# A change to a kernel

A Trainium2 kernel in raw Bass. Each change is traced through the code before it is run; then its result is given, and at the end why.

## The inputs

From the reference program:

~~~python
D_MODEL = 1024
BATCH = 1
SEQ = 256
DEPTH = 2
N_BRANCH = 4
ROPE_THETA = 500000.0
NORM_EPS = 1e-6
NEG_INF = -1e30
QBLOCK = 128
MAX_POS_OFFSET = 1024
A_GROUPS = 4
A_GROUP_DIM = 64
A_WIDTH = A_GROUPS * A_GROUP_DIM
A_CHUNK = 128
B_HEADS = 4
B_HEAD_DIM = 64
B_WIDTH = B_HEADS * B_HEAD_DIM
B_ROT_DIM = B_HEAD_DIM // 4
MOBA_BLOCK = 256
MOBA_TOPK = 3
MOBA_QCHUNK = 64
C_HEADS = 4
C_Q_RANK = 192
C_KV_RANK = 128
C_NOPE_DIM = 64
C_ROPE_DIM = 32
C_V_DIM = 64
C_QK_DIM = C_NOPE_DIM + C_ROPE_DIM
C_WIDTH = C_HEADS * C_V_DIM
D_WIDTH = 256
D_CONV = 31
FFN_DIM = 2816
N_EXPERTS = 8
TOP_K = 2
EXPERT_DIM = 1408
EXPERT_ROWS = 512
N_DENSE = (DEPTH + 1) // 2
N_MOE = DEPTH // 2
GATE_COLS = N_BRANCH * D_MODEL
A_COLS = 2 * A_WIDTH
B_COLS = 3 * B_WIDTH
C_COLS = C_Q_RANK + C_KV_RANK + C_ROPE_DIM
D_COLS = 2 * D_WIDTH
IN_COLS = GATE_COLS + A_COLS + B_COLS + C_COLS + D_COLS
kernel_name = 'hybrid_gated_gmlp_moba_mla_conv_moe_trunk'
~~~

The reference program's inputs, by name, type and shape:

~~~text
x: float32 [1, 256, 1024]
positions: int32 [1, 256]
attn_norm: float32 [2, 1024]
ffn_norm: float32 [2, 1024]
w_in: float32 [2, 1024, 6240]
a_ln_g: float32 [2, 256]
a_ln_b: float32 [2, 256]
a_ws: float32 [2, 4, 128, 128]
a_bs: float32 [2, 4, 128]
b_qn: float32 [2, 64]
b_kn: float32 [2, 64]
c_cq_norm: float32 [2, 192]
c_ckv_norm: float32 [2, 128]
c_w_uq: float32 [2, 192, 384]
c_w_ukv: float32 [2, 128, 512]
c_qn: float32 [2, 96]
c_kn: float32 [2, 96]
d_conv_w: float32 [2, 31, 256]
d_conv_b: float32 [2, 256]
d_ln_g: float32 [2, 256]
d_ln_b: float32 [2, 256]
w_branch: float32 [2, 4, 256, 1024]
w_out: float32 [2, 1024, 1024]
ffn_w_gate: float32 [1, 1024, 2816]
ffn_w_up: float32 [1, 1024, 2816]
ffn_w_down: float32 [1, 2816, 1024]
moe_router: float32 [1, 1024, 8]
moe_router_b: float32 [1, 8]
moe_w_gate: float32 [1, 8, 1024, 1408]
moe_w_up: float32 [1, 8, 1024, 1408]
moe_w_down: float32 [1, 8, 1408, 1024]
~~~

## The kernel

This version passes the check below. Parts that the changes do not touch are left out, as marked.

~~~python
from contextlib import ExitStack
import numpy as np
import concourse.bass as bass
from concourse import mybir
F32 = mybir.dt.float32
F32R = mybir.dt.float32r
I32 = mybir.dt.int32
U32 = mybir.dt.uint32
ALU = mybir.AluOpType
ACT = mybir.ActivationFunctionType
AX_X = mybir.AxisListType.X
P = 128
D = 1024
T = 256
# ... lines 15 to 18 left out
BW = 256
HEADS = 4
HD = 64
B_ROT = 16
CQ, CKV, CR = 192, 128, 32
C_QK = HD + CR
D_CONV = 31
FFN = 2816
NE = 8
EDIM = 1408
GATES = NB * D
REST = 2 * BW + 3 * BW + (CQ + CKV + CR) + 2 * BW
EPS = 1e-6
NEG = -1e30
THETA = 500000.0
A_U, A_V = 0, BW
B_Q, B_K, B_V = 2 * BW, 3 * BW, 4 * BW
C_Q = 5 * BW
C_R = C_Q + CQ + CKV
D_A = C_R + CR
D_G = D_A + BW
PIECE = 2048
# ... lines 41 to 47 stand in the diff
W0 = GATE0 + 3 * STEPS
MIX_PIECES = W0 + 4
PARTS = 6
FSTEP = 256
FSTEPS = FFN // FSTEP
FFN_BASE = MIX_PIECES
MOE_BASE = 2 * MIX_PIECES + 3 * FSTEPS
ESTEPS = [512, 512, 384]
ES = len(ESTEPS)
PASS_PIECES = 18
SLOTS = 128
PASSES = 12
OFFSET = -MOE_BASE % RING
def gate_piece(j):
    return GATE0 + 3 * j
def branch_piece(j):
    return GATE0 + 3 * j + 2
def piece_half(s):
    if s < GATE0:
        return 2 * CHUNKS[s // 2][1]
    return HALF // 2 if s < W0 and (s - GATE0) % 3 == 2 else HALF
def h_bank(k, m, g):
# ... lines 70 to 89 left out
def build_trunk(nc, a, out):
    with ExitStack() as ctx:
# ... lines 92 to 105 left out
        ym = place("ym", [P, MT, D])
# ... lines 107 to 132 left out
        prj = place("prj", [P, MT, REST])
# ... lines 134 to 138 left out
        zpad = place("zpad", [P, 2, D_CONV - 1 + T])
# ... lines 140 to 143 left out
        cw = place("cw", [P, 2, D_CONV])
# ... lines 145 to 147 left out
        cwr = place("cwr", [P, BW])
# ... lines 149 to 151 left out
        again = place("again", [P, 2, BW])
# ... lines 153 to 203 left out
        ysq = ym[:, :, :].rearrange("p m d -> p (m d)")
        cn = scr1[:, 0:MT * 320].rearrange("p (m c) -> p m c", m=MT)
        kc = scr1[:, 0:MT * HEADS * C_QK].rearrange("p (m c) -> p m c", m=MT)
        bank = [ctx.enter_context(nc.psum_tensor(f"bank{i}", [P, 512], F32)) for i in range(8)]
# ... lines 208 to 215 left out
        pool_seq, dve_seq, act_seq = sem("pool_seq"), sem("dve_seq"), sem("act_seq")
# ... lines 217 to 221 left out
        hT_mm, hT_hi, hT_lo = sem("hT_mm"), sem("hT_hi"), sem("hT_lo")
        prj_ev = sem("prj_ev")
        wprep_mm, wprep_ev = sem("wprep_mm"), sem("wprep_ev")
# ... lines 225 to 229 left out
        b_sq, bms, bms_root, bqk_ready = sem("b_sq"), sem("bms"), sem("bms_root"), sem("bqk_ready")
        qT_mm, qT_ev = sem("qT_mm"), sem("qT_ev")
        sc_mm, sc_ev, mx_ready, ex_done, pn_ready = (sem("sc_mm"), sem("sc_ev"), sem("mx_ready"), sem("ex_done"),
# ... lines 233 to 237 left out
        glu_ready, zT_mm = sem("glu_ready"), sem("zT_mm")
# ... lines 239 to 245 left out
        zpad_ready = sem("zpad_ready")
# ... lines 247 to 281 left out
        def split_hi(eng, pc, n=HALF):
            eng.wait_ge(raw_in[pc.slot], pc.landed)
            for hf in range(2):
                if pc.first >= PARTS // 2:
                    eng.wait_ge(w_used, 2 * pc.number + hf + 1 - PARTS)
                nc.scalar.copy(whi[pc.part(hf)][:, 0:n], pc.raw[:, hf * n:(hf + 1) * n]).then_inc(hi_done, 1)
# ... lines 288 to 307 left out
        n_chunk = len(CHUNKS)
        block = ctx.enter_context(nc.Block())
        @block.sync
        def _(sp):
# ... lines 312 to 318 left out
            def mixer_stream(l):
                pcs = mixer_pieces(l)
                w = a['w_in'][l].rearrange("(k p) n -> p k n", p=P)
                for ci, (c0, n) in enumerate(CHUNKS):
                    for part in range(2):
                        fetch(pcs[2 * ci + part], w[:, 4 * part:4 * part + 4, GATES + c0:GATES + c0 + n], 4, n)
# ... lines 325 to 381 left out
        def _(pool):
# ... lines 383 to 391 left out
            def load_params(l):
# ... lines 393 to 399 left out
                row(again[:, 0, :], vec('a_ln_g').to_broadcast([P, BW]))
                row(again[:, 1, :], vec('a_ln_b').to_broadcast([P, BW]))
# ... lines 402 to 406 left out
                row(cwr[0:D_CONV, :], a['d_conv_w'][l])
# ... lines 408 to 415 left out
            nc.gpsimd.memset(mean_w[:, :], 1.0 / BW)
# ... lines 417 to 439 left out
            load_params(1)
            load_gain(2)
            load_gain(3)
        @block.tensor
        def _(pe):
            def transposed_h(k):
                for m in range(MT):
                    for g in range(2):
                        pe.wait_ge(h_ready, 4 * k + 2 * m + g + 1)
                        for j in range(4):
                            last = nc.tensor.transpose(bank[h_bank(k, m, g)][:, P * j:P * (j + 1)],
                                                       hm[:, m, P * (4 * g + j):P * (4 * g + j + 1)], ident[:, :])
                        last.then_inc(hT_mm, 1)
            def prep(l):
                pe.wait_ge(param_in, 16 * N_PARAM * (l + 1))
                pe.wait_ge(hT_lo, 8 * l + 4)
                for g in range(4):
                    nc.tensor.transpose(bank[7][:, P * g:P * (g + 1)], wsr[:, g, :], ident[:, :])
                for c in range(2):
                    last = nc.tensor.transpose(bank[6][:, 32 * c:32 * c + D_CONV], cwr[0:D_CONV, P * c:P * (c + 1)],
                                               ident[0:D_CONV, 0:D_CONV])
# ... lines 461 to 466 stand in the diff
                    nc.tensor.transpose(bank[4][:, 256 + o:256 + o + P], cn[:, m, CQ:CQ + CKV], ident[:, :])
                    last = nc.tensor.transpose(bank[5][0:CQ - P, o:o + P], cn[:, m, P:CQ], ident[:, :])
                last.then_inc(cnT_mm, 1)
            def c_up(l):
                pe.wait_ge(cnT_ev, l + 1)
                pe.wait_ge(wprep_ev, l + 1)
                for m in range(MT):
                    t = slice(P * m, P * (m + 1))
                    nc.tensor.matmul(bank[4 + m][:, 0:384], cT[:, 0, t], uq[:, 0, :], start=True, stop=False)
                    nc.tensor.matmul(bank[4 + m][:, 0:384], cT[0:CQ - P, 2, t], uq[0:CQ - P, 1, :], start=False,
                                     stop=True)
                    last = nc.tensor.matmul(bank[6 + m][:, :], cT[:, 1, t], ukv[:, :], start=True, stop=True)
                last.then_inc(up_mm, 1)
            def c_qkT(l):
                pe.wait_ge(cqk_ready, l + 1)
                pe.wait_ge(az_ev, l + 1)
                pe.wait_ge(o_lo[0], l + 1)
                for w, src in enumerate((ctq, kc)):
                    for hd in range(HEADS):
                        for m in range(MT):
                            b = bank[4 + 2 * w + hd // 2]
# ... lines 488 to 491 left out
            def b_qkT(l):
                pe.wait_ge(bqk_ready, l + 1)
                pe.wait_ge(sc_ev, 8 * l + 4)
                for w in range(2):
                    for c in range(2):
                        for m in range(MT):
                            last = nc.tensor.transpose(bank[4 + w][:, T * c + P * m:T * c + P * (m + 1)],
                                                       prj[:, m, B_Q + BW * w + P * c:B_Q + BW * w + P * (c + 1)],
                                                       ident[:, :])
                    last.then_inc(qT_mm, 1)
            def scores(l, which):
                n = 2 * l + which
                pe.wait_ge(qT_ev, n + 1)
                if which:
                    pe.wait_ge(o_lo[2], l + 1)
                for hd in range(HEADS):
                    if which == 0:
                        q, k = qkT[0:C_QK, 0, hd, :], qkT[0:C_QK, 1, hd, :]
                    else:
                        o = HD * (hd % 2)
                        q = qkT[o:o + HD, 0, hd // 2, :]
                        k = qkT[o:o + HD, 0, 2 + hd // 2, :]
                    nc.tensor.matmul(bank[4 + hd][:, 0:P], q[:, 0:P], k[:, 0:P], start=True, stop=True)
                    nc.tensor.matmul(bank[4 + hd][:, P:384], q[:, P:T], k[:, 0:T], start=True,
                                     stop=True).then_inc(sc_mm, 1)
            def probs_T(l, which):
# ... lines 518 to 524 stand in the diff
                        last = nc.tensor.transpose(bank[4 + hd][:, P * j:P * (j + 1)],
                                                   probs[:, hd, P * j:P * (j + 1)], ident[:, :])
                    last.then_inc(pT_mm, 1)
            def values(l, which):
                n = 2 * l + which
                pe.wait_ge(pT_ev, n + 1)
                for hd in range(HEADS):
                    o = HD * (hd % 2)
                    c = T * (hd // 2)
                    if which == 0:
                        v = [ckv[:, m, 128 * hd + HD:128 * (hd + 1)] for m in range(MT)]
                    else:
                        v = [prj[:, m, B_V + HD * hd:B_V + HD * (hd + 1)] for m in range(MT)]
                    nc.tensor.matmul(bank[4][o:o + HD, c:c + T], v[0], pT[:, hd, 0:T], start=True, stop=False)
                    last = nc.tensor.matmul(bank[4][o:o + HD, c + P:c + T], v[1], pT[:, hd, T:384], start=False,
# ... lines 540 to 550 stand in the diff
                pe.wait_ge(vln_ready, l + 1)
                pe.wait_ge(up_ev, l + 1)
                for m in range(MT):
                    for g in range(4):
                        o = BW * m + HD * g
                        last = nc.tensor.matmul(bank[4][:, o:o + HD], wsT[:, g, :],
                                                prj[:, m, A_V + HD * g:A_V + HD * (g + 1)], start=True, stop=True)
                last.then_inc(az_mm, 1)
            def a_oT(l):
                pe.wait_ge(az_ev, l + 1)
                for c in range(2):
                    for m in range(MT):
                        last = nc.tensor.transpose(bank[6][:, T * c + P * m:T * c + P * (m + 1)],
                                                   prj[:, m, A_U + P * c:A_U + P * (c + 1)], ident[:, :])
                last.then_inc(o_mm[0], 1)
            def d_mean(l, src, ready, done, b):
                pe.wait_ge(ready, l + 1)
                for c in range(2):
                    last = nc.tensor.matmul(bank[b][:, 0:T], mean_w[:, :], src[:, c, :], start=(c == 0),
                                            stop=(c == 1))
                last.then_inc(done, 1)
            def tile_by_tile(pc, k, tokens):
# ... lines 573 to 584 left out
            def mixer(l):
# ... lines 586 to 596 left out
                def branch(j):
# ... lines 598 to 600 left out
                    if j == 0:
                        pe.wait_ge(prj_ev, n_chunk * l + 5)
# ... lines 603 to 611 left out
                def merged_T(g):
                    if g:
                        pe.wait_ge(yT_lo, 4 * l + 2)
                    for m in range(MT):
                        pe.wait_ge(br_ev, 2 * STEPS * l + 2 * (6 + g) + m + 1)
                        for j in range(4):
                            last = nc.tensor.transpose(bank[4 + m][:, P * j:P * (j + 1)],
                                                       ym[:, m, P * (4 * g + j):P * (4 * g + j + 1)], ident[:, :])
                        last.then_inc(yT_mm, 1)
                def out_piece(j):
                    if j == 0:
                        pe.wait_ge(yT_lo, 4 * l + 2)
                        pe.wait_ge(gate_sig, 2 * STEPS * (l + 1))
                    if j == 2:
                        pe.wait_ge(yT_lo, 4 * l + 4)
                    for hf in range(2):
                        wh, wl = w_half(pe, pcs[W0 + j], hf, HALF, D)
                        k = 2 * j + hf
                        for m in range(MT):
                            t = slice(P * m, P * (m + 1))
                            for c in range(2):
                                last = mm3(bank[sum_bank(1, m, c)][:, :], yTh[:, k, t], yTl[:, k, t],
                                           wh[:, 0, 512 * c:512 * (c + 1)], wl[:, 0, 512 * c:512 * (c + 1)],
                                           k == 0, k == KD - 1)
# ... lines 636 to 656 stand in the diff
                    if s == 16:
                        values(l, 0)
                    if s == 17:
                        scores(l, 1)
                    if s == 20:
# ... lines 662 to 670 stand in the diff
                    if s == 34:
                        merged_T(1)
                for ci, (c0, n) in enumerate(CHUNKS):
                    for part in range(2):
                        if ci == 0:
                            pe.wait_ge(hT_lo, 8 * l + 2 * part + 2)
                        if ci >= 2 and part == 0:
                            pe.wait_ge(prj_ev, n_chunk * l + ci - 1)
                        columns(2 * ci + part, part, n, 2 * (ci % 2))
                        small(2 * ci + part)
                for j in range(STEPS):
                    if j == 0:
                        pe.wait_ge(prj_ev, n_chunk * l + 4)
                    else:
                        pe.wait_ge(gate_sig, 2 * STEPS * l + 2 * j)
                    for part in range(2):
                        columns(gate_piece(j) + part, part, 512, 2)
                        small(gate_piece(j) + part)
                    branch(j)
                    small(branch_piece(j))
                for j in range(3):
                    out_piece(j)
# ... lines 693 to 695 left out
            def gate_up(pc, col, n, out_bank, st_h, st_l, tiles, first=False):
                for hf in range(2):
                    if first:
                        pe.wait_ge(hT_lo, 4 + 2 * hf + 2)
# ... lines 700 to 748 left out
            def router():
                pe.wait_ge(hT_lo, 16)
# ... lines 751 to 869 left out
        def _(act_e):
# ... lines 871 to 875 left out
            def square_sum(k, m):
                return nc.scalar.activation(ym[:, m, :], x[:, m, :], ACT.Square, accum_out=ssum[:, m:m + 1])
            def norm_upper(k, m):
                for g in range(2):
                    act_e.wait_ge(hT_mm, 4 * k + 2 * m + g + 1)
                    nc.scalar.copy(hTh[:, 4 * g:4 * g + 4, P * m:P * (m + 1)],
# ... lines 882 to 901 left out
            def attention_exp(l, which, m):
                if m == 0:
                    act_e.wait_ge(mx_ready, 2 * l + which + 1)
                for hd in range(HEADS):
                    seg = probs[:, hd, 0:P] if m == 0 else probs[:, hd, P:384]
                    last = nc.scalar.activation(seg, seg, ACT.Exp, bias=stat[:, 4 * m + hd:4 * m + hd + 1],
                                                accum_out=stat[:, 8 + 4 * m + hd:9 + 4 * m + hd])
                last.then_inc(ex_done, 1)
            def probs_T_ev(l, which):
                n = 2 * l + which
                for hd in range(HEADS):
                    act_e.wait_ge(pT_mm, 4 * n + hd + 1)
                    last = nc.scalar.copy(pT[:, hd, :], bank[4 + hd][:, 0:384])
                last.then_inc(pT_ev, 1)
            def o_upper(l, i, b):
                n = BRANCH_ORDER[i]
                act_e.wait_ge(o_mm[n], l + 1)
                nc.scalar.copy(oTh[:, i, :, :], bank[b][:, :].rearrange("p (c t) -> p c t", t=T)).then_inc(o_hi[n], 1)
            def mixer(l):
                pcs = mixer_pieces(l)
                def chunk_ev(ci):
                    c0, n = CHUNKS[ci]
                    act_e.wait_ge(w_used, 2 * pcs[2 * ci + 1].number + 2)
                    if ci == 0:
# ... lines 926 to 941 stand in the diff
                    act_e.wait_ge(up_mm, l + 1)
                    k4 = kc.rearrange("p m (h c) -> p m h c", h=HEADS)
                    for m in range(MT):
                        kv = bank[6 + m][:, :].rearrange("p (h c) -> p h c", h=HEADS)
                        nc.scalar.copy(ctq[:, m, :], bank[4 + m][:, 0:384])
                        nc.scalar.copy(k4[:, m, :, 0:HD], kv[:, :, 0:HD])
                        nc.scalar.copy(k4[:, m, :, HD:C_QK],
                                       prj[:, m, C_R:C_R + CR].unsqueeze(1).to_broadcast([P, HEADS, CR]))
                    v4 = ckv[:, :, :].rearrange("p m (h c) -> p m h c", h=HEADS)
                    kv = [bank[6 + m][:, :].rearrange("p (h c) -> p h c", h=HEADS) for m in range(MT)]
                    link(nc.scalar.copy(v4[:, 0, :, HD:2 * HD], kv[0][:, :, HD:2 * HD]))
                    nc.scalar.activation(ysq[:, 0:768].rearrange("p (m c) -> p m c", m=MT), ctq[:, :, :], ACT.Square)
                    nc.scalar.activation(ysq[:, 768:1536].rearrange("p (m c) -> p m c", m=MT), kc, ACT.Square)
                    nc.scalar.copy(v4[:, 1, :, HD:2 * HD], kv[1][:, :, HD:2 * HD]).then_inc(up_ev, 1)
                def gate_ev(j):
                    act_e.wait_ge(w_used, 2 * pcs[gate_piece(j) + 1].number + 2)
                    if 2 * STEPS * l + 2 * j - 2 > 0:
                        act_e.wait_ge(br_ev, 2 * STEPS * l + 2 * j - 2)
                    for m in range(MT):
                        nc.scalar.activation(gsig[:, j % 2, m, :], bank[2 + m][:, :], ACT.Sigmoid,
                                             scale=rstd[:, 1, m:m + 1]).then_inc(gate_sig, 1)
                def merged_upper(g):
                    for m in range(MT):
                        act_e.wait_ge(yT_mm, 4 * l + 2 * g + m + 1)
                        nc.scalar.copy(yTh[:, 4 * g:4 * g + 4, P * m:P * (m + 1)],
                                       bank[4 + m][:, :].rearrange("p (k t) -> p k t", t=P)).then_inc(yT_hi, 1)
                for s in range(MIX_PIECES):
                    if s + 2 < MIX_PIECES:
                        split_hi(act_e, pcs[s + 2], piece_half(s + 2))
                    elif s + 2 == MIX_PIECES:
# ... lines 972 to 1009 stand in the diff
                                last = nc.scalar.copy(qkT[0:C_QK, w, 2 * c:2 * c + 2, :],
                                                      bank[4 + 2 * w + c][0:C_QK, :].rearrange("p (h t) -> p h t", t=T))
# ... lines 1012 to 1030 stand in the diff
                        o_upper(l, 1, 4)
                    if s == 18:
                        attention_exp(l, 1, 0)
                    if s == 19:
# ... lines 1035 to 1046 stand in the diff
                        gate_ev((s - GATE0) // 3)
                    if s == 20:
                        probs_T_ev(l, 1)
                    if s == 31:
                        merged_upper(0)
                    if s == W0:
                        merged_upper(1)
            def ffn():
                def sigmoid(i, pu):
                    act_e.wait_ge(w_used, 2 * pu.number + 2)
                    for m in range(MT):
                        nc.scalar.activation(sig[:, m, :], bank[4 + m][:, 0:FSTEP], ACT.Silu,
                                             scale=rstd[:, 1, m:m + 1]).then_inc(sig_ready, 1)
                def turned(i, par):
                    act_e.wait_ge(aT_mm, i + 1)
                    nc.scalar.copy(aTh[par][:, :, :],
                                   bank[6 + par][:, :].rearrange("p (k t) -> p k t", t=T)).then_inc(aT_hi, 1)
                def body(i, par, first, it, per, ahead=True):
                    pu = Piece(first + 1, it, per)
                    split_hi(act_e, pu)
                    split_hi(act_e, Piece(first + 2, it, per))
                    sigmoid(i, pu)
# ... lines 1069 to 1082 left out
            def expert_pass(p, before=None):
# ... lines 1084 to 1086 left out
                def turned(st):
                    act_e.wait_ge(e_aT_mm, ES * p + st + 1)
                    n = ESTEPS[st]
                    nc.scalar.copy(aTh[st % 2][:, :, :].rearrange("p k t -> p (k t)")[:, 0:n],
# ... lines 1091 to 1095 left out
                for j, (kind, st, part) in enumerate(ORDER):
# ... lines 1097 to 1102 left out
                    if kind == "u" and part and st == 0:
                        act_e.wait_ge(pick_mm, p + 1)
                        nc.scalar.copy(pickT[:, :], bank[7][:, 0:T]).then_inc(pickT_ev, 1)
# ... lines 1106 to 1112 left out
            def gathered_upper(q, halves=(0, 1)):
                for g in halves:
                    act_e.wait_ge(gat_mm, 2 * q + g + 1)
                    nc.scalar.copy(xgh[:, 4 * g:4 * g + 4, :],
# ... lines 1117 to 1130 left out
            nc.scalar.copy(wrh[:, :, :], wr[:, :, :]).then_inc(wr_hi, 1)
# ... lines 1132 to 1136 left out
            nc.scalar.copy(lgT[0:NE, :], bank[7][0:NE, 0:T]).then_inc(lgT_ev, 1)
# ... lines 1138 to 1150 left out
        def _(dve):
# ... lines 1152 to 1157 left out
            def lower_hT(k):
                for g in range(2):
                    for m in range(MT):
                        dve.wait_ge(hT_hi, 4 * k + 2 * m + g + 1)
                        o = slice(P * m, P * (m + 1))
                        V.tensor_tensor(hTl[:, 4 * g:4 * g + 4, o],
                                        bank[h_bank(k, m, g)][:, :].rearrange("p (k t) -> p k t", t=P),
                                        hTh[:, 4 * g:4 * g + 4, o].bitcast(F32), ALU.subtract).then_inc(hT_lo, 1)
# ... lines 1166 to 1225 left out
            def prep(l):
# ... lines 1227 to 1229 left out
                V.memset(zpad[:, :, 0:D_CONV - 1], 0.0)
                V.tensor_copy(cw[:, :, :], bank[6][:, 0:64].rearrange("p (c j) -> p c j", c=2)[:, :, 0:D_CONV]
                              ).then_inc(wprep_ev, 1)
            def c_norm_latents(l):
                dve.wait_ge(c_sq, l + 1)
                lat = prj[:, :, C_Q:C_Q + 320]
                sq = scr0[:, 0:640].rearrange("p (m c) -> p m c", m=MT)
                V.tensor_reduce(stat[:, 16:18], sq[:, :, 0:CQ], AX_X, ALU.add)
                V.tensor_reduce(stat[:, 18:20], sq[:, :, CQ:320], AX_X, ALU.add).then_inc(cms, 1)
                dve.wait_ge(cms_root, l + 1)
                link(V.reciprocal(stat[:, 16:20], stat[:, 16:20]))
                dve.wait_ge(param_in, 16 * N_PARAM * (l + 1))
                for m in range(MT):
                    V.scalar_tensor_tensor(out=cn[:, m, 0:CQ], in0=lat[:, m, 0:CQ], scalar=stat[:, 16 + m:17 + m],
                                           in1=cngain[:, 0:CQ], op0=ALU.mult, op1=ALU.mult)
                    last = V.scalar_tensor_tensor(out=cn[:, m, CQ:320], in0=lat[:, m, CQ:320],
                                                  scalar=stat[:, 18 + m:19 + m], in1=cngain[:, CQ:320],
                                                  op0=ALU.mult, op1=ALU.mult)
                last.then_inc(cn_ready, 1)
# ... lines 1249 to 1277 left out
            def b_sum_qk(l):
                dve.wait_ge(b_sq, l + 1)
                sq = ym[:, :, 0:512].rearrange("p m (h c) -> p m h c", h=8)
                V.tensor_reduce(stat[:, 20:36].rearrange("p (m h) -> p m h", m=MT), sq, AX_X,
                                ALU.add).then_inc(bms, 1)
            def b_rotate_qk(l):
                qk = prj[:, :, B_Q:B_Q + 512]
# ... lines 1285 to 1296 left out
            def softmax_start(l, which):
                scale = (C_QK if which == 0 else HD) ** -0.5
                n = 2 * l + which
                for hd in range(HEADS):
                    dve.wait_ge(sc_mm, 4 * n + hd + 1)
                    V.scalar_tensor_tensor(out=probs[:, hd, :], in0=bank[4 + hd][:, 0:384], scalar=scale,
                                           in1=tri384[:, :], op0=ALU.mult, op1=ALU.add).then_inc(sc_ev, 1)
                dve.wait_ge(sc_ev, 4 * n + 4)
                V.tensor_reduce(stat[:, 0:4], probs[:, :, 0:P], AX_X, ALU.max, negate=True)
                V.tensor_reduce(stat[:, 4:8], probs[:, :, P:384], AX_X, ALU.max, negate=True).then_inc(mx_ready, 1)
            def softmax_end(l, which, m):
                dve.wait_ge(ex_done, 2 * (2 * l + which) + m + 1)
                own_sums = stat[:, 8 + 4 * m:12 + 4 * m]
                link(V.reciprocal(own_sums, own_sums))
                seg = probs[:, :, P:384] if m else probs[:, :, 0:P]
                ins = V.tensor_tensor(seg, seg, own_sums.unsqueeze(2).to_broadcast([P, HEADS, T if m else P]), ALU.mult)
                if m:
                    ins.then_inc(pn_ready, 1)
            def o_lower(l, i, b):
                n = BRANCH_ORDER[i]
                dve.wait_ge(o_hi[n], l + 1)
# ... lines 1318 to 1324 stand in the diff
                for m in range(MT):
                    last = V.bn_aggr(stat[:, 40 + 2 * m:42 + 2 * m], stat[:, 46 + 6 * m:52 + 6 * m])
                link(last)
                V.tensor_copy(stat[:, 36:38], stat[:, 40:44:2]).then_inc(ams, 1)
                dve.wait_ge(ams_root, l + 1)
                link(V.reciprocal(stat[:, 38:40], stat[:, 40:44:2]))
                for m in range(MT):
                    v = prj[:, m, A_V:A_V + BW]
                    last = V.tensor_scalar(v, v, stat[:, 36 + m:37 + m], stat[:, 38 + m:39 + m], ALU.subtract, ALU.mult)
                link(last)
                v = prj[:, :, A_V:A_V + BW]
                link(V.tensor_tensor(v, v, again[:, 0, :].unsqueeze(1).to_broadcast([P, MT, BW]), ALU.mult))
                V.tensor_tensor(v, v, again[:, 1, :].unsqueeze(1).to_broadcast([P, MT, BW]),
                                ALU.add).then_inc(vln_ready, 1)
            def a_gate(l):
                dve.wait_ge(az_mm, l + 1)
                z = bank[4][:, :].rearrange("p (m c) -> p m c", m=MT)
                for g in range(4):
                    u = prj[:, :, A_U + HD * g:A_U + HD * (g + 1)]
                    last = V.scalar_tensor_tensor(out=u, in0=z[:, :, HD * g:HD * (g + 1)], scalar=abs_[:, g:g + 1],
# ... lines 1345 to 1356 stand in the diff
                        dve.wait_ge(dve_seq, own[0] - 1)
                    z = zpad[:, c, j:j + T]
                    if j == 0:
                        ins = V.tensor_scalar(dacc[:, c, :], z, cw[:, c, 0:1], dcol[:, 0, c:c + 1], ALU.mult, ALU.add)
                    else:
                        ins = V.scalar_tensor_tensor(out=dacc[:, c, :], in0=z, scalar=cw[:, c, j:j + 1],
                                                     in1=dacc[:, c, :], op0=ALU.mult, op1=ALU.add)
                    own[0] += 1
                    ins.then_inc(dve_seq, 1)
                if first + n == 2 * D_CONV:
                    dve.wait_ge(dve_seq, own[0])
                    V.engine_nop().then_inc(conv_ready, 1)
            def d_center(l):
                dve.wait_ge(dmean_mm, l + 1)
                link(V.tensor_tensor(dxc[:, :, :], dacc[:, :, :],
                                     bank[6][:, 0:T].unsqueeze(1).to_broadcast([P, 2, T]), ALU.subtract))
                V.tensor_tensor(zpad[:, :, 0:T], dxc[:, :, :], dxc[:, :, :], ALU.mult).then_inc(dsq_ready, 1)
            def d_finish(l):
                dve.wait_ge(dms_root, l + 1)
                link(V.reciprocal(dsd, dsd))
                link(V.tensor_tensor(dxc[:, :, :], dxc[:, :, :], dsd.unsqueeze(1).to_broadcast([P, 2, T]), ALU.mult))
                for c in range(2):
                    last = V.tensor_scalar(dxc[:, c, :], dxc[:, c, :], dcol[:, 1, c:c + 1], dcol[:, 2, c:c + 1],
                                           ALU.mult, ALU.add)
                last.then_inc(dlin_ready, 1)
                dve.wait_ge(dsig_ready, l + 1)
                V.tensor_tensor(dacc[:, :, :], dxc[:, :, :], zpad[:, :, 0:T], ALU.mult).then_inc(do_ready, 1)
            def merge(l, j, pc):
                i, c = j // 2, j % 2
                dve.wait_ge(gate_sig, 2 * STEPS * l + 2 * j + 2)
                dve.wait_ge(w_used, 2 * pc.number + 2)
                for m in range(MT):
                    y = ym[:, m, 512 * c:512 * (c + 1)]
                    g = gsig[:, j % 2, m, :]
                    if i == 0:
                        V.tensor_tensor(y, g, bank[m][:, :], ALU.mult).then_inc(br_ev, 1)
                    else:
                        V.tensor_tensor(g, g, bank[m][:, :], ALU.mult).then_inc(dve_seq, 1)
                        own[0] += 1
                if i:
                    for m in range(MT):
                        y = ym[:, m, 512 * c:512 * (c + 1)]
                        dve.wait_ge(dve_seq, own[0] + m + 1 - MT)
                        V.tensor_tensor(y, y, gsig[:, j % 2, m, :], ALU.add).then_inc(br_ev, 1)
            def merged_lower(l, g):
                for m in range(MT):
                    dve.wait_ge(yT_hi, 4 * l + 2 * g + m + 1)
                    o = slice(P * m, P * (m + 1))
                    V.tensor_tensor(yTl[:, 4 * g:4 * g + 4, o], bank[4 + m][:, :].rearrange("p (k t) -> p k t", t=P),
                                    yTh[:, 4 * g:4 * g + 4, o].bitcast(F32), ALU.subtract).then_inc(yT_lo, 1)
# ... lines 1407 to 1438 stand in the diff
                    if s == 14:
                        softmax_end(l, 0, 1)
                    if s == 16:
                        o_lower(l, 1, 4)
# ... lines 1443 to 1448 stand in the diff
                    if s == 21:
# ... lines 1450 to 1462 stand in the diff
                    if s == 31:
                        merged_lower(l, 0)
                    if s == W0:
                        merged_lower(l, 1)
                V.engine_nop().then_inc(layer_done, 1)
            def ffn():
                def gated(i):
                    for m in range(MT):
                        dve.wait_ge(sig_ready, 2 * i + m + 1)
                        ins = V.scalar_tensor_tensor(out=act[:, m, :], in0=bank[4 + m][:, FSTEP:2 * FSTEP],
                                                     scalar=rstd[:, 1, m:m + 1], in1=sig[:, m, :], op0=ALU.mult,
                                                     op1=ALU.mult)
                        if m:
                            ins.then_inc(act_ready, 1)
                def turned(i, par):
                    dve.wait_ge(aT_hi, i + 1)
                    V.tensor_tensor(aTl[par][:, :, :], bank[6 + par][:, :].rearrange("p (k t) -> p k t", t=T),
                                    aTh[par][:, :, :].bitcast(F32), ALU.subtract).then_inc(aT_lo, 1)
                def body(i, par, first, it, per, ahead=True):
                    split_lo(dve, Piece(first + 1, it, per))
                    split_lo(dve, Piece(first + 2, it, per))
# ... lines 1484 to 1666 left out
~~~

## The check

Each version is built for the chip and then run in the instruction-level simulator with its race detector on. The run must end, and the outputs must be finite and agree with the reference within bounds. A version can fail by a data race, a semaphore race, a deadlock, NaN or inf, wrong values, a read of memory that it has not written, or a refusal by the build. The simulator fills memory that was never written with NaN and refuses most reads of bytes that still belong to an earlier tile.

## Change 1, to the kernel above

~~~diff
--- before.py
+++ after.py
@@ -41,7 +41,7 @@
 HALF = PIECE // 2
 RING = 3
 ERING = 6
-CHUNKS = [(C_Q, 352), (A_U, 512), (B_Q, 384), (B_Q + 384, 384), (D_A, 512)]
+CHUNKS = [(D_A, 512), (C_Q, 352), (A_U, 512), (B_Q, 384), (B_Q + 384, 384)]
 BRANCH_ORDER = [0, 2, 1, 3]
 STEPS = 2 * NB
 GATE0 = 2 * len(CHUNKS)
@@ -461,6 +461,7 @@
                 last.then_inc(wprep_mm, 1)
             def c_latent_T(l):
                 pe.wait_ge(cn_ready, l + 1)
+                pe.wait_ge(zpad_ready, l + 1)
                 for m in range(MT):
                     o = P * m
                     nc.tensor.transpose(bank[4][:, o:o + P], cn[:, m, 0:P], ident[:, :])
@@ -518,7 +519,6 @@
                 n = 2 * l + which
                 pe.wait_ge(pn_ready, n + 1)
                 if which == 0:
-                    pe.wait_ge(zpad_ready, l + 1)
                     pe.wait_ge(qT_ev, n + 2)
                 for hd in range(HEADS):
                     for j in range(3):
@@ -540,11 +540,11 @@
                                             stop=True)
                 last.then_inc(o_mm[2 - which], 1)
             def d_zT(l):
+                pe.wait_ge(hT_lo, 8 * l + 4)
                 pe.wait_ge(glu_ready, l + 1)
-                pe.wait_ge(sc_ev, 8 * l + 4)
                 for c in range(2):
                     for m in range(MT):
-                        last = nc.tensor.transpose(bank[6][:, T * c + P * m:T * c + P * (m + 1)],
+                        last = nc.tensor.transpose(bank[5][:, T * c + P * m:T * c + P * (m + 1)],
                                                    dxc[:, m, P * c:P * (c + 1)], ident[:, :])
                 last.then_inc(zT_mm, 1)
             def a_z(l):
@@ -636,21 +636,21 @@
                         last.then_inc(w_used, 1)
                 def small(s):
                     if s == 2:
+                        d_zT(l)
                         prep(l)
-                    if s == 3:
+                    if s == 5:
                         c_latent_T(l)
-                    if s == 4:
+                    if s == 6:
                         c_up(l)
-                    if s == 6:
+                    if s == 7:
                         a_z(l)
                     if s == 8:
                         a_oT(l)
-                    if s == 9:
+                    if s == 10:
                         c_qkT(l)
-                    if s == 10:
+                    if s == 11:
                         scores(l, 0)
-                    if s == 11:
-                        d_zT(l)
+                    if s == 13:
                         b_qkT(l)
                     if s == 15:
                         probs_T(l, 0)
@@ -662,9 +662,9 @@
                         probs_T(l, 1)
                     if s == 21:
                         values(l, 1)
-                    if s == 26:
+                    if s == 24:
                         d_mean(l, dacc, conv_ready, dmean_mm, 6)
-                    if s == 27:
+                    if s == 25:
                         d_mean(l, zpad[:, :, 0:T], dsq_ready, dvar_mm, 7)
                     if s == 31:
                         merged_T(0)
@@ -926,16 +926,16 @@
                         act_e.wait_ge(rstd_ready, 2 * l + 1)
                     for m in range(MT):
                         b = bank[2 * (ci % 2) + m]
-                        w = BW if ci == 4 else n
+                        w = BW if ci == 0 else n
                         last = nc.scalar.mul(prj[:, m, c0:c0 + w], b[:, 0:w], rstd[:, 1, m:m + 1])
-                    if ci == 4:
+                    if ci == 0:
                         for m in range(MT):
                             last = nc.scalar.activation(prj[:, m, D_G:D_G + BW], bank[m][:, BW:2 * BW], ACT.Sigmoid,
                                                         scale=rstd[:, 1, m:m + 1])
                     last.then_inc(prj_ev, 1)
                 def square_latents():
                     lat = prj[:, :, C_Q:C_Q + 320]
-                    act_e.wait_ge(prj_ev, n_chunk * l + 1)
+                    act_e.wait_ge(prj_ev, n_chunk * l + 2)
                     nc.scalar.activation(scr0[:, 0:640].rearrange("p (m c) -> p m c", m=MT), lat,
                                          ACT.Square).then_inc(c_sq, 1)
                 def up_evict():
@@ -972,38 +972,43 @@
                         split_hi(act_e, after_mixer(l, 0))
                     if s == 1:
                         chunk_ev(0)
+                    if s == 2:
+                        act_e.wait_ge(zT_mm, l + 1)
+                        nc.scalar.copy(zpad[:, :, D_CONV - 1:D_CONV - 1 + T],
+                                       bank[5][:, :].rearrange("p (c t) -> p c t", t=T)).then_inc(zpad_ready, 1)
+                    if s == 3:
+                        chunk_ev(1)
                         square_latents()
-                    if s == 2:
+                    if s == 4:
                         act_e.wait_ge(cms, l + 1)
                         nc.scalar.activation(stat[:, 16:18], stat[:, 16:18], ACT.Sqrt, bias=eps[:, 0:1], scale=1.0 / CQ)
                         nc.scalar.activation(stat[:, 18:20], stat[:, 18:20], ACT.Sqrt, bias=eps[:, 0:1],
                                              scale=1.0 / CKV).then_inc(cms_root, 1)
-                    if s == 3:
-                        chunk_ev(1)
+                    if s == 5:
                         act_e.wait_ge(cnT_mm, l + 1)
                         nc.scalar.copy(cT[:, 0:2, :], bank[4][:, :].rearrange("p (c t) -> p c t", t=T))
                         nc.scalar.copy(cT[0:CQ - P, 2, :], bank[5][0:CQ - P, 0:T]).then_inc(cnT_ev, 1)
-                    if s == 4:
+                        chunk_ev(2)
+                    if s == 6:
                         act_e.wait_ge(ams, l + 1)
                         nc.scalar.activation(stat[:, 40:44:2], stat[:, 41:45:2], ACT.Sqrt,
                                              bias=eps[:, 0:1]).then_inc(ams_root, 1)
                         up_evict()
-                    if s == 5:
-                        chunk_ev(2)
+                    if s == 7:
+                        chunk_ev(3)
                         act_e.wait_ge(qms, l + 1)
                         nc.scalar.activation(stat[:, 20:36], stat[:, 20:36], ACT.Sqrt, bias=eps[:, 0:1],
                                              scale=1.0 / C_QK).then_inc(qms_root, 1)
-                    if s == 7:
-                        chunk_ev(3)
                     if s == 8:
-                        act_e.wait_ge(prj_ev, n_chunk * l + 4)
-                        nc.scalar.activation(ym[:, :, 0:512], prj[:, :, B_Q:B_Q + 512], ACT.Square).then_inc(b_sq, 1)
                         o_upper(l, 0, 6)
                     if s == 9:
+                        chunk_ev(4)
+                        act_e.wait_ge(prj_ev, n_chunk * l + 5)
+                        nc.scalar.activation(ym[:, :, 0:512], prj[:, :, B_Q:B_Q + 512], ACT.Square).then_inc(b_sq, 1)
+                    if s == 10:
                         act_e.wait_ge(bms, l + 1)
                         nc.scalar.activation(stat[:, 20:36], stat[:, 20:36], ACT.Sqrt, bias=eps[:, 0:1],
                                              scale=1.0 / HD).then_inc(bms_root, 1)
-                        chunk_ev(4)
                         for w in range(2):
                             act_e.wait_ge(qT_mm, 4 * l + 1 + w)
                             for c in range(2):
@@ -1012,19 +1017,16 @@
                         last.then_inc(qT_ev, 1)
                     if s == 11:
                         gate_ev(0)
-                        act_e.wait_ge(zT_mm, l + 1)
-                        nc.scalar.copy(zpad[:, :, D_CONV - 1:D_CONV - 1 + T],
-                                       bank[6][:, :].rearrange("p (c t) -> p c t", t=T)).then_inc(zpad_ready, 1)
+                    if s == 12:
+                        attention_exp(l, 0, 0)
+                    if s == 13:
+                        attention_exp(l, 0, 1)
                         act_e.wait_ge(sc_mm, 8 * l + 4)
                         for w in range(2):
                             act_e.wait_ge(qT_mm, 4 * l + 3 + w)
                             last = nc.scalar.copy(qkT[:, 0, 2 * w:2 * w + 2, :],
                                                   bank[4 + w][:, :].rearrange("p (h t) -> p h t", t=T))
                         last.then_inc(qT_ev, 1)
-                    if s == 12:
-                        attention_exp(l, 0, 0)
-                    if s == 13:
-                        attention_exp(l, 0, 1)
                     if s == 15:
                         probs_T_ev(l, 0)
                     if s == 16:
@@ -1035,12 +1037,13 @@
                         attention_exp(l, 1, 1)
                     if s == 21:
                         o_upper(l, 2, 4)
-                    if s == 27:
+                    if s == 25:
                         act_e.wait_ge(dvar_mm, l + 1)
                         nc.scalar.activation(dsd, bank[7][:, 0:T], ACT.Sqrt, bias=eps[:, 0:1]).then_inc(dms_root, 1)
-                    if s == 28:
+                    if s == 26:
                         act_e.wait_ge(dlin_ready, l + 1)
                         nc.scalar.activation(zpad[:, :, 0:T], dxc[:, :, :], ACT.Sigmoid).then_inc(dsig_ready, 1)
+                    if s == 27:
                         act_e.wait_ge(do_ready, l + 1)
                         nc.scalar.copy(oTh[:, 3, :, :], dacc[:, :, :]).then_inc(o_hi[3], 1)
                     if GATE0 < s < W0 and (s - GATE0) % 3 == 1 and s > GATE0 + 1:
@@ -1318,7 +1321,7 @@
                 V.tensor_tensor(oTl[:, i, :, :], bank[b][:, :].rearrange("p (c t) -> p c t", t=T),
                                 oTh[:, i, :, :].bitcast(F32), ALU.subtract).then_inc(o_lo[n], 1)
             def a_norm(l):
-                dve.wait_ge(prj_ev, n_chunk * l + 2)
+                dve.wait_ge(prj_ev, n_chunk * l + 3)
                 for m in range(MT):
                     V.bn_stats(stat[:, 46 + 6 * m:52 + 6 * m], prj[:, m, A_V:A_V + BW])
                 link(V.engine_nop())
@@ -1345,12 +1348,13 @@
                                                   in1=u, op0=ALU.add, op1=ALU.mult)
                 last.then_inc(az_ev, 1)
             def glu(l):
-                dve.wait_ge(prj_ev, n_chunk * l + 5)
+                dve.wait_ge(prj_ev, n_chunk * l + 1)
                 V.tensor_tensor(dxc[:, :, :], prj[:, :, D_A:D_A + BW], prj[:, :, D_G:D_G + BW],
                                 ALU.mult).then_inc(glu_ready, 1)
             def conv_taps(l, first, n):
                 if first == 0:
                     dve.wait_ge(zpad_ready, l + 1)
+                    dve.wait_ge(wprep_ev, l + 1)
                 for i in range(first, first + n):
                     j, c = i // 2, i % 2
                     if j:
@@ -1407,32 +1411,32 @@
             def mixer(l):
                 pcs = mixer_pieces(l)
                 merges = {12: 0, 15: 1, 18: 2, 21: 3, 24: 4, 27: 5, 30: 6, 33: 7}
-                taps = {13: (0, 8), 14: (8, 4), 16: (12, 6), 17: (18, 2), 19: (20, 10), 20: (30, 8), 22: (38, 10),
-                        23: (48, 10), 25: (58, 4)}
+                taps = {3: (0, 4), 4: (4, 2), 5: (6, 10), 7: (16, 2), 13: (18, 5), 14: (23, 5), 16: (28, 7), 19: (35, 4),
+                        20: (39, 3), 22: (42, 10), 23: (52, 10)}
                 for s in range(MIX_PIECES):
                     if s + 2 < MIX_PIECES:
                         split_lo(dve, pcs[s + 2], piece_half(s + 2))
                     elif s + 2 == MIX_PIECES:
                         split_lo(dve, after_mixer(l, 0))
                     if s == 2:
-                        c_norm_latents(l)
+                        glu(l)
                         prep(l)
                     if s == 4:
+                        c_norm_latents(l)
+                    if s == 6:
                         a_norm(l)
-                    if s == 5:
+                    if s == 7:
                         c_sum_qk(l)
-                    if s == 6:
+                    if s == 8:
+                        a_gate(l)
                         c_scale_qk(l)
-                    if s == 7:
-                        a_gate(l)
+                    if s == 9:
                         c_rotate_qk(l)
-                    if s == 8:
                         o_lower(l, 0, 6)
-                    if s == 9:
+                    if s == 10:
                         b_sum_qk(l)
-                    if s == 10:
                         b_rotate_qk(l)
-                        glu(l)
+                    if s == 11:
                         softmax_start(l, 0)
                     if s == 13:
                         softmax_end(l, 0, 0)
@@ -1443,6 +1447,7 @@
                     if s == 17:
                         softmax_start(l, 1)
                     if s == 19:
+                        conv_taps(l, *taps[s])
                         softmax_end(l, 1, 0)
                     if s == 20:
                         softmax_end(l, 1, 1)
@@ -1450,13 +1455,13 @@
                         o_lower(l, 2, 4)
                     if s in merges:
                         merge(l, merges[s], pcs[s])
-                    if s in taps:
+                    if s in taps and s != 19:
                         conv_taps(l, *taps[s])
+                    if s == 24:
+                        d_center(l)
                     if s == 26:
-                        d_center(l)
+                        d_finish(l)
                     if s == 28:
-                        d_finish(l)
-                    if s == 29:
                         dve.wait_ge(o_hi[3], l + 1)
                         V.tensor_tensor(oTl[:, 3, :, :], dacc[:, :, :], oTh[:, 3, :, :].bitcast(F32),
                                         ALU.subtract).then_inc(o_lo[3], 1)
~~~

### Trace

1. Hunks in order, facts only.
- `CHUNKS`: D_A first, so ci 0=D_A (pieces 0,1), 1=C_Q (2,3), 2=A_U (4,5), 3=B_Q (6,7), 4=B_Q+384 (8,9).
- `c_latent_T` gains a `zpad_ready` wait; `probs_T` loses one.
- `d_zT`: waits `hT_lo` instead of `sc_ev`, target bank 6 becomes bank 5.
- PE `small`: d_zT at 2, c_latent_T 5, c_up 6, a_z 7, c_qkT 10, scores(0) 11, b_qkT 13, d_mean 24 and 25.
- ACT: the `ci == 0` forms in `chunk_ev`, `square_latents` count +2, evictions at other steps, zpad copy from bank 5 at 2, b_sq at 9, the D-branch tail at 25, 26, 27.
- DVE: `a_norm` waits +3, `glu` +1, `conv_taps` adds `wprep_ev`; new `taps`, and new steps for glu, c_norm, a_norm, c and b work, d_center, d_finish and the oTl write.

2. prj_ev counts. ACT does chunk_ev(0..4) at steps 1, 3, 5, 7, 9. glu needs D_A: +1, right. Latents need C_Q: +2, right. a_norm needs A_U: +3, right. b_sq needs both B chunks: +5, right. D_A has `w = BW if ci == 0` and its sigmoid reads `bank[m]`; ci 0 uses bank[0+m], so bank and chunk agree. Columns of ci 2, 3, 4 wait +1, +2, +3, each the previous owner of that bank pair. Gate 0 uses banks 2,3 and waits +4 (ci 3); branch(0) waits +5 before banks 0,1 (ci 4). Piece sizes follow CHUNKS; 4*512 = 2048 = PIECE.

3. Could the engines lock up? `split_hi` for piece s+2 waits `2*(s+2)+hf+1-6`, which is the use of piece s-1. So ACT or DVE step t needs PE only through columns(t-1), and PE columns(s) needs ACT/DVE step s-2. small(s) may therefore wait on steps up to s+1; order inside a step remains.
- Step 2: PE d_zT waits glu_ready; DVE runs `glu(l)` before `prep(l)`, and glu needs ACT step 1. PE then does prep, giving wprep_mm to DVE. ACT waits zT_mm. With glu and prep swapped on either engine this would close a cycle; as written it does not.
- Steps 3-5: c_sq (ACT 3), cms (DVE 4), cms_root (ACT 4), cn_ready (DVE 4), PE small(5), cnT_mm, ACT 5, which then runs chunk_ev(2).
- Step 6: a_norm on DVE needs +3 from ACT 5 and gives ams; ACT gives ams_root, then waits up_mm from small(6), whose waits are cnT_ev (ACT 5) and wprep_ev (DVE 2).
- Step 7: a_z needs vln_ready and up_ev, both from step 6. ACT chunk_ev(3), then qms from DVE 7.
- Steps 8, 9: a_gate needs az_mm (7); a_oT needs az_ev (8); ACT o_upper 8; DVE o_lower 9.
- Step 10: c_qkT needs cqk_ready and o_lo[0] from DVE 9. ACT waits bms (DVE 10, from b_sq at ACT 9), gives bms_root, then takes qT_mm. b_rotate_qk follows on DVE.
- Steps 11-13: scores(0) needs qT_ev; softmax_start at DVE 11; exp at ACT 12. At ACT 13 the second exp precedes the qT_mm wait, and b_qkT needs bqk_ready (10) and sc_ev (11). No cycle appears.

4. PSUM bank 5: `d_zT` writes it at small(2). Are the h transposes drained? `hT_lo, 8l+4` covers all four lowers of k=2l. The ACT read of bank 5 ends with zpad_ready, and c_latent_T waits `zpad_ready, l + 1` before its own bank 5 write. Prep writes only 6 and 7, so no shared bank there.

5. Banks 6 and 7 next. c_up writes 4-7: 4,5 drained by cnT_ev, prep's transposes by wprep_ev. a_oT writes bank 6 after a_z waited up_ev on the same PE. c_qkT writes 4-7: bank 4 drained by az_ev, bank 6 by o_lo[0]. scores(0) waits qT_ev. b_qkT writes 4,5 after sc_ev of all four heads. probs_T(0) waits `qT_ev, n+2` for 4,5; pn_ready covers 6,7. The removed zpad_ready guarded bank 6, which zT no longer touches.

6. d_mean at small(24), bank 6: the last holder is probs_T(1) at 20, drained by pT_ev, which values(1) waited at 21. Bank 7 is the same. merged_T at 31 uses 4,5 only.

7. zpad at step 2: DVE memsets columns 0:30 while ACT writes 30:286. The Bytes are disjoint. Taps at DVE 3 read both; `zpad_ready` orders the ACT part, and the memset precedes the cw copy that raises wprep_ev on a FIFO queue, which the added wait covers. In layer 1, the ACT write follows do_ready, which is after d_finish's last zpad read; PE's read ended with dvar_mm.

8. Taps now read `dcol` before `c_norm_latents` waits param_in on DVE (step 4). Does anything order the DMA? PE prep waits param_in at full count, then raises wprep_mm; DVE prep needs PE's transposes, and c_up's dependence on wprep_ev shows its role. The exact wprep_mm wait line is left out, but reading banks 6 and 7 without it could not have passed. Ordered transitively.

9. Taps coverage: (0,4) (4,2) (6,10) (16,2) gives 18; +5=23, +5=28, +7=35, +4=39, +3=42, +10=52, +10=62 = 2*31. First trip i=0,1 starts dacc; i=2 waits own-1, so tap 0 is complete. Middle, i=23 at step 14: own-1 leaves only the newest DVE increment open, and tap 21 is older. Last, i=61: conv_ready after `dve_seq, own[0]`. Step 19 runs its taps once, because of `and s != 19`, and before step 20.

10. D tail. conv_ready DVE 23, PE 24, d_center 24, PE 25, ACT 25, d_finish 26. d_finish waits dsig_ready from ACT 26, which precedes gate_ev(5) there; merge 5 is at 27. do_ready, ACT 27, DVE 28, before branch piece 30. dacc's layer-1 overwrite at step 3 follows DVE's own o_hi[3] wait.

11. Reused scratch. stat[20:36]: c_scale reads at DVE 8, b_sum writes at DVE 10. ym: b_sq is written at ACT 9 after ACT waited qms at 7, so c_sum's read of ysq is done; merge 0 at 12 follows b_sum at 10. qkT: ACT 13 waits sc_mm 8l+4 before overwriting.

12. dxc and dacc are now live from steps 2 and 3, beside cT, scr0 and scr1. Their allocation is left out. If dacc were a view of scr0 or scr1 the latents would clobber it; no printed line shows that.

13. Weighing: counts, banks and step order all close. The riskiest new access is the early zT write into bank 5 with its ACT read, closed by `pe.wait_ge(zpad_ready, l + 1)` in c_latent_T; the residual risk is the unseen placement of dacc and dxc. The forecast is that the version passes.

Verdict before the run: it passes the check (chance of passing: 85 in 100).

### Result

The version passed the check. It also gave the right result on a Trainium2 chip.

## Why change 1 passed

A near version failed with a data race:

~~~text
RaceCondition: Single-core race (core 0)
READ(zpad_100) without proper synchronization with prior op WRITE(zpad_100) which is DVE instruction #34, but this READ is only synchronized with DVE instructions through #32.
Prior Instruction I-6471 : DVE Memset out=[dt.float32@zpad_100_set:[[572, 128], [286, 2], [1, 30]]] mode=Const constant=0 
[cut]
~~~

From that version to this one:

~~~diff
--- before.py
+++ after.py
@@ -1355,4 +1355,5 @@
                 if first == 0:
                     dve.wait_ge(zpad_ready, l + 1)
+                    dve.wait_ge(wprep_ev, l + 1)
                 for i in range(first, first + n):
                     j, c = i // 2, i % 2
~~~

The weakest place is the first taps, moved from DVE step 13 to `3: (0, 4)`, one step after `V.memset(zpad[:, :, 0:D_CONV - 1], 0.0)` in `prep`. The tap view `zpad[:, c, j:j + T]` with j = 0 covers columns 0 to 255, so it reads those zeros. `zpad_ready` orders only ACT's write of columns 30 to 285. Its chain goes back through `zT_mm` to `glu_ready`, raised by the DVE instruction before `prep`, so it says nothing about the memset.

The line that holds is `dve.wait_ge(wprep_ev, l + 1)`. The increment sits on the `cw` copy, issued after the memset on the strictly FIFO DVE queue. The near version lacks only this line, and its message names the memset `[1, 30]` on rows of 286 as DVE #34, with the read synchronized only through #32, likely `glu`. `cw` would also be unordered there; the message does not show it.

The rule comes from the message, and the vector engine page of the Trainium skill agrees: queue order and the DRAIN do not make a same-engine read after write safe. Before the change a printed chain protected the zeros: `wprep_ev`, `c_up`, `up_mm`, `up_ev`, `a_z`, `az_mm`, `a_gate` at step 7, long before the taps.

The trace in hindsight. The forecast was right. Step 7 decided it: it pairs memset and tap and closes them with the added wait, though it names bank 5 as the riskiest only in step 13. Step 3 is false in "With glu and prep swapped on either engine this would close a cycle": on PE, `prep` waits only `param_in` and `hT_lo`, so that swap closes none; on DVE it does, since `wprep_mm` would follow `d_zT`, which waits `glu_ready`. Step 3 is also false in "ACT or DVE step t needs PE only through columns(t-1)": `chunk_ev` and `gate_ev` on ACT and `merge` on DVE wait `w_used` for a later piece, as `chunk_ev(0)` at ACT step 1 waits for piece 1, so `small(s)` may not wait on such a step s+1. The waits that the trace then lists for PE's `small(s)` all reach back to step s or earlier, so its finding of no cycle stands. Step 9's sum to 62 and step 2's counts recount correctly. Step 4 holds whatever the unprinted `h_bank` gives, because its wait covers all four lowers; step 8 rests on the unprinted `wprep_mm` wait and on the old version passing, step 12 on unprinted placements. The check's pass settles the doubt over `dacc` and `dxc`; the chip run gave right values.

To carry over. When reads are moved close behind a write on the same Vector engine, check that a wait reaches an increment carried by that write or by a later Vector compute instruction (not by a trailing nop), or that an explicit drain stands between them; a semaphore from another engine covers the Vector instructions only up to the one its own chain started from.
